# A change to a kernel

A Trainium2 kernel in raw Bass. Each change is traced through the code before it is run; then its result is given, and at the end why.

## The inputs

From the reference program:

~~~python
D_MODEL = 1024
BATCH = 1
SEQ = 1024
DEPTH = 1
D_MIX = D_MODEL
D_REC = D_MIX // 2
N_REC_BLOCKS = 8
REC_BLOCK = D_REC // N_REC_BLOCKS
CONV_WIDTH = 4
RGLRU_C = 8.0
D_ATT = D_MIX - D_REC
HEAD_DIM = 64
N_HEADS = D_ATT // HEAD_DIM
Q_BLOCK = 128
D_IN_PROJ = 2 * D_REC + 3 * D_ATT + N_HEADS
N_EXPERTS = 32
TOP_K = 4
D_EXPERT = D_MODEL
SWIGLU_LIMIT = 7.0
SWIGLU_ALPHA = 1.702
EXPERT_BLOCK = 128
EPS = 1e-6
kernel_name = "hybrid_rglru_fox_moe_layer"
_drawn_inputs = setup_inputs
def setup_inputs(seed: int = 0) -> dict:
    key = jax.random.key(seed)
    ks = jax.random.split(key, 24)
    f32 = jnp.float32
    L = DEPTH
    def nrm(k, shape, scale):
        return jax.random.normal(k, shape, f32) * scale
    a0 = jax.random.uniform(ks[9], (L, D_REC), f32, 0.9, 0.999)
    sig = a0 ** (1.0 / RGLRU_C)
    rg_lambda = jnp.log(sig) - jnp.log1p(-sig)
    return {
        "x": nrm(ks[0], (BATCH, SEQ, D_MODEL), 1.0),
        "ln1_w": 1.0 + nrm(ks[1], (L, D_MODEL), 0.02),
        "w_in": nrm(ks[2], (L, D_MODEL, D_IN_PROJ), D_MODEL ** -0.5),
        "conv_w": nrm(ks[3], (L, CONV_WIDTH, D_REC), CONV_WIDTH ** -0.5),
        "conv_b": nrm(ks[4], (L, D_REC), 0.02),
        "w_rg_a": nrm(ks[5], (L, N_REC_BLOCKS, REC_BLOCK, REC_BLOCK), REC_BLOCK ** -0.5),
        "b_rg_a": nrm(ks[6], (L, D_REC), 0.02),
        "w_rg_i": nrm(ks[7], (L, N_REC_BLOCKS, REC_BLOCK, REC_BLOCK), REC_BLOCK ** -0.5),
        "b_rg_i": nrm(ks[8], (L, D_REC), 0.02),
        "rg_lambda": rg_lambda,
        "b_forget": jax.random.uniform(ks[10], (L, N_HEADS), f32, 1.0, 4.0),
        "q_norm_w": 1.0 + nrm(ks[11], (L, HEAD_DIM), 0.02),
        "k_norm_w": 1.0 + nrm(ks[12], (L, HEAD_DIM), 0.02),
        "rec_out_norm_w": 1.0 + nrm(ks[13], (L, D_REC), 0.02),
        "attn_out_norm_w": 1.0 + nrm(ks[14], (L, D_ATT), 0.02),
        "w_out": nrm(ks[15], (L, D_MIX, D_MODEL), D_MIX ** -0.5),
        "ln2_w": 1.0 + nrm(ks[16], (L, D_MODEL), 0.02),
        "w_router": nrm(ks[17], (L, D_MODEL, N_EXPERTS), D_MODEL ** -0.5),
        "b_router": nrm(ks[18], (L, N_EXPERTS), 0.01),
        "w_gate_up": nrm(ks[19], (L, N_EXPERTS, D_MODEL, 2 * D_EXPERT), D_MODEL ** -0.5),
        "b_gate_up": nrm(ks[20], (L, N_EXPERTS, 2 * D_EXPERT), 0.02),
        "w_down": nrm(ks[21], (L, N_EXPERTS, D_EXPERT, D_MODEL), D_EXPERT ** -0.5),
        "b_down": nrm(ks[22], (L, N_EXPERTS, D_MODEL), 0.02),
    }
def setup_inputs(seed=0):
    import zlib
    import numpy as np
    out = dict(_drawn_inputs(seed))
    spreads = {}
    factors = {'b_rg_a': 4.714,
     'b_rg_i': 4.983,
     'q_norm_w': 2.759,
     'k_norm_w': 2.759,
     'b_gate_up': 6.825,
     'b_down': 7.832}
    for name, (base, spread) in spreads.items():
        noise = np.random.default_rng([zlib.crc32(name.encode()), seed]).standard_normal(out[name].shape)
        drawn = base * np.exp(spread * noise) if base else spread * noise
        out[name] = __import__('jax').numpy.asarray(drawn.astype(out[name].dtype))
    for name, factor in factors.items():
        out[name] = (out[name] * factor).astype(out[name].dtype)
    return out
~~~

## The kernel

This version passes the check below. Parts that the changes do not touch are left out, as marked.

~~~python
from contextlib import ExitStack
import concourse.bass as bass
from concourse import mybir
P = 128
D = 1024
S = 1024
T = S // P
KT = D // P
DR = 512
CT = DR // P
H, HD = 8, 64
TAPS = 4
E_, TOPK = 32, 4
CHUNK = 256
NB = CHUNK // P
# ... lines 16 to 18 left out
EPS = 1e-6
# ... lines 20 to 25 left out
KIB = 1024
# ... lines 27 to 30 left out
        self.eng, self.sem, self.n = eng, sem, 0
# ... lines 32 to 35 left out
def stage_a(nc, m, a):
    with ExitStack() as ctx:
        def at(name, shape, dt, off):
            return nc.alloc_sbuf_tensor_at("A_" + name, shape, dt, offset=m.base + off)
        def sem(name):
            m.done_sems.append(nc.alloc_semaphore(name="A_" + name))
            return m.done_sems[-1]
        def psum(name, shape):
            return ctx.enter_context(nc.psum_tensor("A_" + name, shape, F32))
# ... lines 45 to 56 left out
        gate = at("gate", [P, S], F32, o + 9 * KIB)
        decay = at("decay", [P, S], F32, o + 13 * KIB)
        denom = at("denom", [P, S], F32, o + 17 * KIB)
        rgate = at("rgate", [P, S], F32, o + 21 * KIB)
        igate = at("igate", [P, S], F32, o + 25 * KIB)
# ... lines 62 to 67 stand in the diff
        wf_hi = at("wf_hi", [P, KT, H], F32R, o + 256)
# ... lines 69 to 74 stand in the diff
        f_t = at("f_t", [H, S], F32, 128 * KIB + 28 * KIB + 25 * KIB)
        prm = m.prm
        sm = at("sm", [P, 512], F32, o + 512)
        ln1 = prm[:, 0:8]
        conv_w = prm[:, 8:24].rearrange("p (a c) -> p a c", a=TAPS)
        conv_b = prm[:, 24:28]
        b_a = prm[:, 28:32]
        b_i = prm[:, 32:36]
# ... lines 83 to 88 stand in the diff
        zabs, zexp, zone, zdiff, zmask, zlog = (sm[:, 80 + 64 * i:144 + 64 * i] for i in range(6))
        decay_pos = sm[:, 464:468]
        decay_neg = sm[:, 468:472]
        p_in = [psum(f"p_in{i}", [P, 2, 512]) for i in range(2)]
        p_g = [psum(f"p_g{i}", [P, 2, 512]) for i in range(2)]
# ... lines 94 to 99 left out
        turned, h_hi_s, h_lo_s = sem("turned"), sem("h_hi_s"), sem("h_lo_s")
        whi_s, wlo_s = sem("whi_s"), sem("wlo_s")
        fhi_s, flo_s = sem("fhi_s"), sem("flo_s")
        proj_s = sem("proj_s")
# ... lines 104 to 110 stand in the diff
        dve_step, act_step, pool_step = sem("dve_step"), sem("act_step"), sem("pool_step")
        NW = 20
        def col(n):
            if n < 8:
                return (n // 2) * P + (n % 2) * DR
# ... lines 116 to 130 left out
        def _(pool):
# ... lines 132 to 136 left out
            for row, src in ((40, a.q_norm_w), (41, a.k_norm_w)):
                for half in range(2):
                    pool.dma_start(prm_rows[row:row + 1, half * HD:(half + 1) * HD], src).then_inc(prm_in, 16)
            pool.dma_start(bf[:], a.b_forget[0:1, :].to_broadcast([P, H])).then_inc(prm_in, 16)
            pool.dma_start(wf_st[:], a.w_in[0, :, 5 * DR:5 * DR + H].rearrange("(k p) n -> p k n", p=P)
                           ).then_inc(prm_in, 16)
            step = Chain(pool, pool_step)
            step(pool.memset(m.ident[:], 0.0))
# ... lines 145 to 153 stand in the diff
                                    pattern=[[-1, P]], channel_multiplier=1))
            step(pool.memset(u_pad[:, 0:TAPS], 0.0))
            step(pool.memset(wa[:], 0.0))
            step(pool.memset(wi[:], 0.0))
            pool.memset(sm[:, 480:481], 0.0).then_inc(consts, 1)
            for c in range(CT):
                for half in range(2):
# ... lines 161 to 166 stand in the diff
            step = Chain(act, act_step)
            def split_hi(n):
                act.wait_ge(w_in_s[n % 3], 16 * (n // 3 + 1))
                if n < 16:
                    if n >= 2:
                        act.wait_ge(proj_s, n - 1)
                    act.activation(w_hi[n % 2][:], w_st[n % 3][:], ACT.Copy).then_inc(whi_s, 1)
                else:
                    if n == 16:
                        act.wait_ge(rec_s, CT)
                    act.activation(v_hi[:, :, (n - 16) * P:(n - 15) * P], w_st[n % 3][:], ACT.Copy).then_inc(whi_s, 1)
            def squares(t):
# ... lines 179 to 181 left out
                act.activation(rscale[:], x_rows[:, t, :], ACT.Square, accum_out=ss[:, t:t + 1]).then_inc(squared, 1)
            def root(t):
                act.wait_ge(rstd_pre, t + 1)
                act.activation(rstd[:, t:t + 1], ss[:, t:t + 1], ACT.Sqrt).then_inc(rstd_ok, 1)
            def h_part(g):
                half, k = g // KT, g % KT
                act.wait_ge(turned, g + 1)
                act.activation(h_hi[:, k, half * 512:(half + 1) * 512], p_g[g % 2][:, 0, :], ACT.Copy,
                               scale=ln1[:, k:k + 1]).then_inc(h_hi_s, 1)
# ... lines 191 to 207 left out
            act.activation(wf_hi[:], wf_st[:], ACT.Copy).then_inc(fhi_s, 1)
            def recur(c):
                act.wait_ge(rg_mm, c + 1)
                if c:
                    act.wait_ge(rec_s, c)
                act.activation(rgate[:], p_g[0][:].rearrange("p a b -> p (a b)"), ACT.Sigmoid,
                               bias=b_a[:, c:c + 1]).then_inc(sig_s, 1)
                act.activation(igate[:], p_g[1][:].rearrange("p a b -> p (a b)"), ACT.Sigmoid,
                               bias=b_i[:, c:c + 1]).then_inc(sig_s, 1)
                act.wait_ge(lam_s, 1)
# ... lines 218 to 223 stand in the diff
                act.wait_ge(proj_s, n + 1)
                split_hi(n + 2)
                pin = p_in[n % 2][:].rearrange("p a b -> p (a b)")
                c = n // 2
                if n < 8 and n % 2 == 0:
# ... lines 229 to 231 left out
                    act.activation(u_pad[:, TAPS - 1:TAPS - 1 + S], pin, ACT.Copy).then_inc(u_s, 1)
                    if n == 0:
                        act.wait_ge(f_mm, 1)
                        act.activation(f_t[:], p_g[1][0:H].rearrange("p a b -> p (a b)"), ACT.Copy).then_inc(ft_s, 1)
                        act.wait_ge(lam_abs, 1)
                        act.activation(zexp[:, 0:CT], zabs[:, 0:CT], ACT.Exp, scale=-1.0).then_inc(lam_exp, 1)
                        act.wait_ge(lam_one, 1)
                        act.activation(zlog[:, 0:CT], zone[:, 0:CT], ACT.Ln).then_inc(lam_log, 1)
                    else:
                        recur(c - 1)
                elif n < 8:
                    if c:
                        act.wait_ge(rec_s, c)
                    act.activation(gate[:], pin, ACT.Gelu_apprx_tanh).then_inc(gelu_s, 1)
                else:
                    j = n - 8
                    if j:
# ... lines 249 to 269 stand in the diff
        @block.vector
        def _(dve):
            step = Chain(dve, dve_step)
            def split_lo(n):
# ... lines 274 to 276 left out
                dve.tensor_tensor(lo, w_st[n % 3][:], f32(hi), ALU.subtract).then_inc(wlo_s, 1)
            def log1p_exp(w, turn):
                e, one, diff, mask, log = (q[:, 0:w] for q in (zexp, zone, zdiff, zmask, zlog))
                dve.wait_ge(lam_exp, turn)
                dve.tensor_scalar(one, e, 1.0, None, ALU.add).then_inc(lam_one, 1)
                dve.wait_ge(lam_one, turn)
                step(dve.tensor_scalar(diff, one, -1.0, None, ALU.add))
                step(dve.tensor_scalar(mask, diff, 0.0, None, ALU.is_equal))
                step(dve.tensor_tensor(diff, diff, mask, ALU.add))
                step(dve.reciprocal(diff, diff))
                step(dve.tensor_tensor(diff, diff, e, ALU.mult))
                step(dve.tensor_tensor(mask, mask, e, ALU.mult))
                dve.wait_ge(lam_log, turn)
                step(dve.tensor_tensor(log, log, diff, ALU.mult))
                step(dve.tensor_tensor(log, log, mask, ALU.add))
            def mean(t):
                dve.wait_ge(squared, t + 1)
                step(dve.tensor_scalar(ss[:, t:t + 1], ss[:, t:t + 1], 1.0 / D, EPS, ALU.mult, ALU.add))
                dve.reciprocal(ss[:, t:t + 1], ss[:, t:t + 1]).then_inc(rstd_pre, 1)
# ... lines 296 to 311 left out
            dve.tensor_copy(prm[:], p_g[1][:, 1, 0:50]).then_inc(prm_s, 1)
# ... lines 313 to 325 left out
            dve.tensor_tensor(wf_lo[:], wf_st[:], f32(wf_hi[:]), ALU.subtract).then_inc(flo_s, 1)
            step(dve.tensor_scalar(zdiff[:, 0:CT], lam, -1.0, None, ALU.mult))
            dve.tensor_tensor(zabs[:, 0:CT], zdiff[:, 0:CT], lam, ALU.max).then_inc(lam_abs, 1)
            step(dve.tensor_scalar(z[:, 0:CT], zdiff[:, 0:CT], 0.0, None, ALU.max))
            log1p_exp(CT, 1)
            step(dve.tensor_tensor(z[:, 0:CT], z[:, 0:CT], zlog[:, 0:CT], ALU.add))
# ... lines 332 to 344 stand in the diff
                dve.tensor_tensor(zz, p_g[1][:, 1, 0:T * H].rearrange("p (t h) -> p t h", h=H),
                                  bf[:].unsqueeze(1).to_broadcast([P, T, H]), ALU.add).then_inc(z_s, 1)
            def recur(c):
# ... lines 348 to 358 stand in the diff
                step(dve.tensor_tensor_scan(out=rgate[:], data0=decay[:], data1=igate[:], initial=0.0,
                                            op0=ALU.mult, op1=ALU.add))
                dve.wait_ge(gelu_s, c + 1)
                dve.tensor_tensor(m.rec[:, c, :], rgate[:], gate[:], ALU.mult).then_inc(rec_s, 1)
            for n in range(16):
# ... lines 364 to 380 left out
                        recur(c - 1)
                elif n == 1:
# ... lines 383 to 399 stand in the diff
                pe.matmul(out, hi, xhi, start=first, stop=False)
                pe.matmul(out, hi, xlo, start=False, stop=False)
# ... lines 402 to 404 left out
            pe.transpose(p_g[1][:, 1, 0:50], prm_rows[0:50, :], m.ident[0:50, 0:50]).then_inc(prm_mm, 1)
            def turn(g):
# ... lines 407 to 413 left out
                ins.then_inc(turned, 1)
# ... lines 415 to 418 left out
            def project_all(n):
                pe.wait_ge(wlo_s, n + 1)
                if n >= 2:
                    q = n - 2
                    if q < 8:
# ... lines 424 to 442 stand in the diff
                    pe.wait_ge(z_s, 1)
                else:
                    pe.wait_ge(sig_s, 2 * c)
# ... lines 446 to 450 left out
                ins.then_inc(rg_mm, 1)
# ... lines 452 to 472 left out
            for t in range(T):
                ins = pe.transpose(p_g[1][:, 1, t * H:(t + 1) * H], f_t[:, t * P:(t + 1) * P], m.ident[0:H, 0:H])
            ins.then_inc(f_turned, 1)
            for n in range(2, 16):
                project_all(n)
                if n <= 8 and n % 2 == 0:
# ... lines 479 to 484 stand in the diff
            for t in range(T):
                if t >= 4:
                    pe.wait_ge(v_act, t - 3)
                for k in range(KT):
                    r = slice(t * P, (t + 1) * P)
                    o_ = p_in[(t // 2) % 2][:, t % 2, :]
                    pe.matmul(o_, h_hi[:, k, r], v_hi[:, k, :], start=k == 0, stop=False)
# ... lines 492 to 497 stand in the diff
            return nc.alloc_sbuf_tensor_at("B_" + name, shape, dt, offset=m.base + off)
        def sem(name):
            return ctx.enter_context(nc.semaphore("B_" + name))
        c_key = at("c_key", [P, H, S], F32, 0)
        scores = [at(f"scores{i}", [P, S], F32, (48 + 4 * i) * KIB) for i in range(3)]
        wo_st = at("wo_st", [P, D], F32, 60 * KIB)
        probs_t = [at(f"probs_t{i}", [P, S], F32, (128 + 4 * i) * KIB) for i in range(2)]
        ones = at("ones", [P, 512], F32, 200 * KIB)
# ... lines 506 to 511 stand in the diff
        ones_s, cs_mm, cs_s = sem("ones_s"), sem("cs_mm"), sem("cs_s")
# ... lines 513 to 518 stand in the diff
        NS = len(steps)
        WO_AT = {8 * k + 4: k for k in range(KT)}
# ... lines 521 to 528 left out
        def _(pe):
# ... lines 530 to 538 left out
            pe.wait_ge(cs_s, 2 * H)
# ... lines 540 to 562 left out
            def weigh(n):
# ... lines 564 to 569 left out
                if h == 0 and r >= 2:
                    pe.wait_ge(o_s, r - 1)
# ... lines 572 to 580 left out
                if n:
                    weigh(n - 1)
# ... lines 583 to 588 stand in the diff
                act.wait_ge(neg_s, n + 1)
                act.activation(scores[n % 3][:, 0:L], scores[n % 3][:, 0:L], ACT.Exp, bias=neg_top[:, n:n + 1],
                               accum_out=m.row_sum[:, n:n + 1]).then_inc(exp_s, 1)
                if n % 2 == 0:
# ... lines 593 to 595 left out
                    act.activation(probs_t[n % 2][:, 0:L], p_t[:, 0:L], ACT.Copy).then_inc(turn_act, 1)
                if n in WO_AT:
# ... lines 598 to 603 stand in the diff
            dve.memset(ones[:], 1.0).then_inc(ones_s, 1)
            dve.wait_ge(ones_s, 1)
            for g in range(2 * H):
# ... lines 607 to 610 left out
                dve.tensor_tensor_scan(out=c_key[:, h, half * 512:(half + 1) * 512], data0=ones[:],
                                       data1=p_s[g % 2][:, 0:512],
                                       initial=(c_key[:, h, 511:512] if half else 0.0),
                                       op0=ALU.mult, op1=ALU.add).then_inc(cs_s, 1)
            def subtract(n):
# ... lines 616 to 620 left out
                dve.tensor_tensor_reduce(out=scores[n % 3][:, 0:L], in0=p_s[n % 2][:, 0:L], in1=c_key[:, h, 0:L],
                                         scale=1.0, scalar=-3.0e38, op0=ALU.subtract, op1=ALU.max,
                                         accum_out=top[:, n:n + 1]).then_inc(score_s, 1)
                dve.wait_ge(score_s, n + 1)
                dve.tensor_scalar(neg_top[:, n:n + 1], top[:, n:n + 1], -1.0, None, ALU.mult).then_inc(neg_s, 1)
            def out_rows(r):
                dve.wait_ge(exp_s, H * (r + 1))
# ... lines 628 to 634 left out
            for n in range(NS):
# ... lines 636 to 645 left out
                if n in WO_AT:
                    k = WO_AT[n]
                    dve.wait_ge(wo_hi_s, k + 1)
                    dve.tensor_tensor(m.wo_lo[:, k, :], wo_st[:], f32(m.wo_hi[:, k, :]), ALU.subtract).then_inc(wo_lo_s, 1)
            out_rows(T - 1)
def stage_c(nc, m, a):
    with ExitStack() as ctx:
        def at(name, shape, dt, off):
            return nc.alloc_sbuf_tensor_at("C_" + name, shape, dt, offset=m.base + off)
        def sem(name):
            return ctx.enter_context(nc.semaphore("C_" + name))
        mix_hi = at("mix_hi", [P, 2 * CT, S], F32R, 0)
        mix_lo = at("mix_lo", [P, 2 * CT, S], F32R, 64 * KIB)
        x_res = [at(f"x_res{i}", [P, D], F32, (48 + 4 * i) * KIB) for i in range(2)]
# ... lines 660 to 681 stand in the diff
        dve_step = sem("dve_step")
        block = ctx.enter_context(nc.Block())
        @block.sync
        def _(sp):
# ... lines 686 to 699 left out
            for i in range(2):
                sp.wait_ge(x2_out[i], 16 * (T // 2))
# ... lines 702 to 721 stand in the diff
                act.wait_ge(turned, g + 1)
                act.activation(mix_hi[:, CT + c, half * 512:(half + 1) * 512], p_m[g % 2][:], ACT.Copy,
                               scale=att_w[:, c:c + 1]).then_inc(mix_hi_s, 1)
            for t in range(T):
# ... lines 726 to 732 left out
                act.activation(h2[t % 2][:], x2[t % 2][:], ACT.Square, accum_out=x2_ss[:, t:t + 1]).then_inc(x2_sq, 1)
                act.wait_ge(x2_pre, t + 1)
                act.activation(x2_rs[:, t:t + 1], x2_ss[:, t:t + 1], ACT.Sqrt).then_inc(x2_ok, 1)
# ... lines 736 to 738 left out
                act.activation(h2t[t % 2][:, 0:4, :].rearrange("p k n -> p (k n)"), p_m[0][:], ACT.Copy).then_inc(h2t_s, 1)
                act.activation(h2t[t % 2][:, 4:8, :].rearrange("p k n -> p (k n)"), p_m[1][:], ACT.Copy).then_inc(h2t_s, 1)
# ... lines 741 to 761 stand in the diff
            for g in range(2 * CT):
                c, half = g % CT, g // CT
                r = slice(half * 512, (half + 1) * 512)
                dve.wait_ge(mix_hi_s, CT + g + 1)
                dve.scalar_tensor_tensor(out=mix_lo[:, CT + c, r], in0=p_m[g % 2][:], scalar=att_w[:, c:c + 1],
                                         in1=f32(mix_hi[:, CT + c, r]), op0=ALU.mult, op1=ALU.subtract).then_inc(mix_lo_s, 1)
            dve.wait_ge(in_s, 48)
            def logits(t):
                dve.wait_ge(log_mm, t + 1)
                dve.tensor_tensor(m.logits[:, t, :], p_l[:], br_row[:], ALU.add).then_inc(log_s, 1)
            for t in range(T):
# ... lines 773 to 776 left out
                dve.tensor_tensor(x2[t % 2][:], p_o[t % 2][:], x_res[t % 2][:], ALU.add).then_inc(x2_s, 1)
                dve.wait_ge(x2_sq, t + 1)
                step(dve.tensor_scalar(x2_ss[:, t:t + 1], x2_ss[:, t:t + 1], 1.0 / D, EPS, ALU.mult, ALU.add))
                dve.reciprocal(x2_ss[:, t:t + 1], x2_ss[:, t:t + 1]).then_inc(x2_pre, 1)
                dve.wait_ge(x2_ok, t + 1)
                dve.scalar_tensor_tensor(out=h2[t % 2][:], in0=x2[t % 2][:], scalar=x2_rs[:, t:t + 1], in1=ln2_row[:],
                                         op0=ALU.mult, op1=ALU.mult).then_inc(h2_s, 1)
                if t:
                    logits(t - 1)
# ... lines 786 to 797 stand in the diff
                if g >= 2:
                    pe.wait_ge(mix_lo_s, CT + g - 1)
                for t in range(4):
                    ins = pe.transpose(p_m[g % 2][:, t * P:(t + 1) * P], m.att[:, 4 * half + t, c * P:(c + 1) * P],
                                       m.ident[:])
                ins.then_inc(turned, 1)
            def project(t):
# ... lines 805 to 812 stand in the diff
                    for k in range(2 * CT):
                        o_ = p_o[t % 2][:, w]
# ... lines 815 to 818 left out
            def turn(t):
# ... lines 820 to 822 left out
                else:
                    pe.wait_ge(mix_lo_s, 3 * CT)
# ... lines 825 to 846 left out
def stage_d(nc, m, a):
# ... lines 848 to 851 left out
    with ExitStack() as ctx:
        place = [16 * NSLOT * KIB]
        def at(name, shape, dt):
            n = 4
            for s_ in shape[1:]:
                n *= s_
            off = place[0]
            place[0] += -(-n // 64) * 64
            assert place[0] <= 186 * KIB
            return nc.alloc_sbuf_tensor_at("D_" + name, shape, dt, offset=m.base + off)
        def sem(name):
            return ctx.enter_context(nc.semaphore("D_" + name))
# ... lines 864 to 904 left out
        def _(pool):
# ... lines 906 to 912 left out
            step(pool.affine_select(out=tri[:], in_=ones_b[:], compare_op=ALU.is_gt, fill=0.0, base=0,
                                    pattern=[[1, P]], channel_multiplier=-1))
# ... lines 915 to 1037 left out
def stage_e(nc, m, a, fast):
# ... lines 1039 to 1044 left out
    NG = 8
# ... lines 1046 to 1053 left out
    with ExitStack() as ctx:
        def at(name, shape, dt, off):
            return nc.alloc_sbuf_tensor_at(tag + "_" + name, shape, dt, offset=m.base + off)
        def sem(name):
            return ctx.enter_context(nc.semaphore(tag + "_" + name))
# ... lines 1059 to 1070 left out
        rows = at("rows", [P, NB, D], F32, 144 * KIB)
# ... lines 1072 to 1085 left out
        p_g, p_u, p_d, p_t = ([ctx.enter_context(nc.psum_tensor(f"{tag}_{n}{i}", [P, 2, 256], F32)) for i in range(2)]
                              for n in ("p_g", "p_u", "p_d", "p_t"))
        w_in = m.w_in if fast else [sem(f"w_in{i}") for i in range(NSLOT)]
        hi_s, lo_s, gu_mm, d_mm = sem("hi_s"), sem("lo_s"), sem("gu_mm"), sem("d_mm")
        gate_s, up_s, yt_s, y_rows_s = sem("gate_s"), sem("up_s"), sem("yt_s"), sem("y_rows_s")
        sig_s, prod_s, a_s = sem("sig_s"), sem("prod_s"), sem("a_s")
# ... lines 1092 to 1224 left out
        def _(act):
# ... lines 1226 to 1234 left out
            def y_part(i, j, nb):
# ... lines 1236 to 1239 left out
                for b in range(nb):
                    ins = act.activation(y_rows[:, b, j * CW:(j + 1) * CW], p_t[j % 2][:, b, :], ACT.Copy,
                                         scale=gates[:, b:b + 1])
# ... lines 1243 to 1287 left out
        def _(dve):
            def split_lo(k, c):
                dve.wait_ge(hi_s, k)
                dve.scalar_tensor_tensor(out=w_lo[c % RI][:], in0=staged(c % NG), scalar=SW, in1=w_hi[c % RI][:],
                                         op0=ALU.mult, op1=ALU.subtract,
                                         accum_out=total[:, c % NG:c % NG + 1]).then_inc(lo_s, 1)
# ... lines 1294 to 1483 left out
def stage_f(nc, m, a):
    with ExitStack() as ctx:
        R = 3
        def at(name, shape, dt, off):
            return nc.alloc_sbuf_tensor_at("F_" + name, shape, dt, offset=m.base + off)
        def sem(name):
            return ctx.enter_context(nc.semaphore("F_" + name))
# ... lines 1491 to 1512 left out
        def _(dve):
            step = Chain(dve, step_s)
            for t in range(T):
# ... lines 1516 to 1519 left out
                dve.tensor_tensor(q[:, 0, :], q[:, 0, :], q[:, 4, :], ALU.add).then_inc(sum_s, 1)
class Memory:
    pass
def build(nc, a, stages="ABCDEF"):
    m = Memory()
    m.done_sems = []
    m.base = -(-nc.sbuf_base // 64) * 64
    def at(name, shape, dt, off):
        return nc.alloc_sbuf_tensor_at(name, shape, dt, offset=m.base + off)
    m.qk = at("qk", [P, 2 * CT, S], F32, 64 * KIB)
    m.v = at("v", [P, T, DR], F32, 96 * KIB)
    m.rec = at("rec", [P, CT, S], F32, 112 * KIB)
    m.att = at("att", [P, T, DR], F32, 32 * KIB)
    m.wo_hi = at("wo_hi", [P, KT, D], F32R, 136 * KIB)
    m.wo_lo = at("wo_lo", [P, KT, D], F32R, 168 * KIB)
# ... lines 1535 to 1541 stand in the diff
    m.prm = at("prm", [P, 50], F32, o + 2560)
    m.logits = at("logits", [P, T, E_], F32, 202 * KIB)
    m.x2_d = nc.dram_tensor("x2_rows", (S, D), F32).ap()
    m.expert_d = nc.dram_tensor("expert_rows", (TOPK * S, D), F32).ap()
# ... lines 1546 to 1553 left out
    m.bounds = at("bounds", [1, NV], I32, o + 5 * KIB)
    m.n_items = m.bounds[:, NV - 1:NV]
# ... lines 1556 to 1561 stand in the diff
        with nc.Block():
            pass
# ... lines 1564 to 1595 left out
~~~

## The check

Each version is built for the chip and then run in the instruction-level simulator with its race detector on. The run must end, and the outputs must be finite and agree with the reference within bounds. A version can fail by a data race, a semaphore race, a deadlock, NaN or inf, wrong values, a read of memory that it has not written, or a refusal by the build. The simulator fills memory that was never written with NaN and refuses most reads of bytes that still belong to an earlier tile. The race detector takes semaphore waits and drains, with what follows from them, as order. Queue order serves between TensorE's matmuls and transposes, except in the row-tile case below; on another engine it does not order a compute instruction's write after an earlier compute instruction's read, whatever the distance. It also counts as data races, when nothing orders them, two engines on one PSUM bank and 32-partition quadrant, reads included; two matmuls from different row tiles of one tiling mode into one bank and quadrant; and two Pool instructions in which different Q7 cores both read or both write the same 16 partitions, the cores being counted from each operand's start partition. A wait on an engine's compute instruction covers its earlier compute instructions. Most reads of SBUF or PSUM bytes last written under another tensor's name are refused, padding included.

## Change 1, to the kernel above

~~~diff
--- before.py
+++ after.py
@@ -62,6 +62,7 @@
         o += 32 * KIB
         square = at("square", [P, S], F32, o)
         conv = [square, conv_odd]
+        NR = 4 * CT
         rscale = at("rscale", [P, S], F32, o + 4 * KIB)
         o += 8 * KIB
         wf_st = at("wf_st", [P, KT, H], F32, o)
@@ -69,6 +70,10 @@
         wf_lo = at("wf_lo", [P, KT, H], F32R, o + 512)
         wa = at("wa", [P, CT, P], F32, o + 1024)
         wi = at("wi", [P, CT, P], F32, o + 3072)
+        rs_b = at("rs_b", [3 * 32, S], BF16, o + 1024)
+        head_rows = at("head_rows", [3 * 32, 2 * CT, P], BF16, o + 3072)
+        rs = at("rs", [NR, S], F32, 140 * KIB)
+        rec_sq, rec_rs = denom, rscale
         o += 5 * KIB
         prm_rows = at("prm_rows", [P, P], F32, 188 * KIB)
         bf = at("bf", [P, H], F32, o)
@@ -83,6 +88,7 @@
         lam = prm[:, 36:40]
         qn = prm[:, 40:41]
         kn = prm[:, 41:42]
+        rec_w = prm[:, 42:46]
         ss = sm[:, 0:8]
         rstd = sm[:, 8:16]
         z = sm[:, 16:80]
@@ -104,7 +110,9 @@
         u_s, conv_s, gelu_s = sem("u_s"), sem("conv_s"), sem("gelu_s")
         rg_mm, sig_s, tanh_s, var_s, sqrt_s, rec_s = (sem(n) for n in
                                                       ("rg_mm", "sig_s", "tanh_s", "var_s", "sqrt_s", "rec_s"))
-        qk_s, ms_mm, ms_s, rs_s, qkn_s = (sem(n) for n in ("qk_s", "ms_mm", "ms_s", "rs_s", "qkn_s"))
+        qk_s, sq_s, ms_mm, ms_s, rs_s, qkn_s = (sem(n) for n in ("qk_s", "sq_s", "ms_mm", "ms_s", "rs_s", "qkn_s"))
+        tables, hi_s, mid_s, rest_s, rs_mm = (sem(n) for n in ("tables", "hi_s", "mid_s", "rest_s", "rs_mm"))
+        rec_sq_s, rec_mm, rec_ms, rec_root = (sem(n) for n in ("rec_sq_s", "rec_mm", "rec_ms", "rec_root"))
         v_mm, v_act, f_mm, ft_s, f_turned, z_s = (sem(n) for n in ("v_mm", "v_act", "f_mm", "ft_s", "f_turned", "z_s"))
         lam_abs, lam_exp, lam_one, lam_log, lam_s = (sem(n) for n in
                                                      ("lam_abs", "lam_exp", "lam_one", "lam_log", "lam_s"))
@@ -145,9 +153,9 @@
             step(pool.affine_select(out=m.ident[:], in_=m.ident[:], compare_op=ALU.not_equal, fill=1.0, base=0,
                                     pattern=[[-1, P]], channel_multiplier=1))
             step(pool.tensor_copy(m.ident_b[:], m.ident[:]))
-            step(pool.memset(m.head_ones[:], 0.0))
-            step(pool.memset(m.head_ones[0:HD, 0:HD], 1.0 / HD))
-            step(pool.memset(m.head_ones[HD:P, HD:P], 1.0 / HD))
+            step(pool.memset(m.head_cols[:], 0.0))
+            step(pool.memset(m.head_cols[0:HD, NR - 2:NR - 1], 1.0 / HD))
+            step(pool.memset(m.head_cols[HD:P, NR - 1:NR], 1.0 / HD))
             step(pool.memset(m.rec_ones[:], 1.0 / DR))
             step(pool.memset(m.mask_b[:], 0.0))
             step(pool.affine_select(out=m.mask_b[:], in_=m.mask_b[:], compare_op=ALU.is_ge, fill=-1e30, base=0,
@@ -161,6 +169,16 @@
                     lo, hi = half * HD, (half + 1) * HD
                     pool.dma_start(wa[lo:hi, c, lo:hi], a.w_rg_a[0, 2 * c + half]).then_inc(wblk_in, 16)
                     pool.dma_start(wi[lo:hi, c, lo:hi], a.w_rg_i[0, 2 * c + half]).then_inc(wblk_in, 16)
+            pool.wait_ge(rg_mm, CT)
+            step(pool.memset(rs_b[:], 0.0))
+            step(pool.memset(head_rows[:], 0.0))
+            for q in range(3):
+                rows = head_rows[32 * q:32 * (q + 1)].rearrange("p j (h c) -> p (j h) c", h=2)
+                ins = pool.affine_select(out=rows, in_=rows, compare_op=ALU.not_equal, fill=1.0, base=0,
+                                         pattern=[[-1, NR], [0, HD]], channel_multiplier=1)
+                if q < 2:
+                    step(ins)
+            ins.then_inc(tables, 1)
         N_PRM = 14 * 16
         @block.scalar
         def _(act):
@@ -218,6 +236,7 @@
                 act.wait_ge(sig_s, 2 * c + 1)
                 step(act.activation(decay[:], rgate[:], ACT.Exp, scale=decay_neg[:, c:c + 1]))
                 act.activation(rgate[:], rgate[:], ACT.Tanh, scale=decay_pos[:, c:c + 1]).then_inc(tanh_s, 1)
+                act.activation(denom[:], decay[:], ACT.Square).then_inc(tanh_s, 1)
                 act.wait_ge(var_s, c + 1)
                 act.activation(denom[:], denom[:], ACT.Sqrt).then_inc(sqrt_s, 1)
             for n in range(16):
@@ -249,21 +268,32 @@
                         act.wait_ge(ms_mm, j)
                     act.activation(m.qk[:, j, :], pin, ACT.Copy).then_inc(qk_s, 1)
                     act.wait_ge(qk_s, j + 1)
-                    act.activation(square[:], m.qk[:, j, :], ACT.Square).then_inc(act_step, 1)
-                    step.n += 1
+                    act.activation(square[:], m.qk[:, j, :], ACT.Square).then_inc(sq_s, 1)
                     if j == 0:
                         recur(CT - 1)
-                    else:
-                        act.wait_ge(ms_s, j)
-                        act.activation(rscale[:], rscale[:], ACT.Sqrt).then_inc(rs_s, 1)
+                    elif j <= CT:
+                        act.wait_ge(rec_s, j)
+                        if j > 1:
+                            act.wait_ge(rec_mm, j - 1)
+                        act.activation(rec_sq[:], m.rec[:, j - 1, :], ACT.Square).then_inc(rec_sq_s, 1)
+                    if j == 1:
+                        act.wait_ge(lam_abs, 2)
+                        act.activation(zexp, zabs, ACT.Exp, scale=-1.0).then_inc(lam_exp, 1)
+                    elif j == 2:
+                        act.wait_ge(lam_one, 2)
+                        act.activation(zlog, zone, ACT.Ln).then_inc(lam_log, 1)
+                    elif j == 6:
+                        act.wait_ge(rec_ms, 1)
+                        act.activation(rec_rs[:], rec_rs[:], ACT.Sqrt).then_inc(rec_root, 1)
             for n in (18, 19):
                 split_hi(n)
-            act.wait_ge(ms_s, 8)
-            act.activation(rscale[:], rscale[:], ACT.Sqrt).then_inc(rs_s, 1)
-            act.wait_ge(lam_abs, 2)
-            act.activation(zexp, zabs, ACT.Exp, scale=-1.0).then_inc(lam_exp, 1)
-            act.wait_ge(lam_one, 2)
-            act.activation(zlog, zone, ACT.Ln).then_inc(lam_log, 1)
+            act.wait_ge(tables, 1)
+            act.wait_ge(ms_s, 1)
+            act.activation(rs[:], rs[:], ACT.Sqrt).then_inc(rs_s, 1)
+            act.wait_ge(rs_s, 1)
+            act.activation(rs_b[0:NR, :], rs[:], ACT.Copy).then_inc(hi_s, 1)
+            act.wait_ge(rest_s, 1)
+            act.activation(rs_b[32:32 + NR, :], rs[:], ACT.Copy).then_inc(mid_s, 1)
             for t in range(T):
                 act.wait_ge(v_mm, t + 1)
                 act.activation(m.v[:, t, :], p_in[(t // 2) % 2][:, t % 2, :], ACT.Copy).then_inc(v_act, 1)
@@ -332,13 +362,10 @@
             step(dve.tensor_scalar(decay_pos, z[:, 0:CT], 8.0, None, ALU.mult))
             dve.tensor_scalar(decay_neg, z[:, 0:CT], -8.0, None, ALU.mult).then_inc(lam_s, 1)
             def norm_qk(j):
-                dve.wait_ge(ms_mm, j + 1)
-                step(dve.tensor_scalar(rscale[:], p_g[0][:].rearrange("p a b -> p (a b)"), EPS, None, ALU.add))
-                dve.reciprocal(rscale[:], rscale[:]).then_inc(ms_s, 1)
-                dve.wait_ge(rs_s, j + 1)
-                dve.wait_ge(qk_s, j + 1)
-                step(dve.scalar_tensor_tensor(out=m.qk[:, j, :], in0=m.qk[:, j, :], scalar=(qn if j < 4 else kn),
-                                              in1=rscale[:], op0=ALU.mult, op1=ALU.mult))
+                dve.wait_ge(rs_mm, j + 1)
+                dve.scalar_tensor_tensor(out=m.qk[:, j, :], in0=m.qk[:, j, :], scalar=(qn if j < 4 else kn),
+                                         in1=p_g[(j + 1) % 2][:].rearrange("p a b -> p (a b)"),
+                                         op0=ALU.mult, op1=ALU.mult).then_inc(qkn_s, 1)
             def forget():
                 dve.wait_ge(f_turned, 1)
                 zz = z.rearrange("p (t h) -> p t h", h=H)
@@ -348,11 +375,9 @@
                 dve.wait_ge(sig_s, 2 * c + 2)
                 dve.wait_ge(conv_s, c + 1)
                 step(dve.tensor_tensor(igate[:], igate[:], conv[c % 2][:], ALU.mult))
-                dve.wait_ge(tanh_s, c + 1)
-                step(dve.tensor_scalar(denom[:], rgate[:], 1.0, None, ALU.add))
-                step(dve.reciprocal(denom[:], denom[:]))
-                dve.scalar_tensor_tensor(out=denom[:], in0=rgate[:], scalar=2.0, in1=denom[:],
-                                         op0=ALU.mult, op1=ALU.mult).then_inc(var_s, 1)
+                dve.wait_ge(tanh_s, 2 * c + 2)
+                dve.scalar_tensor_tensor(out=denom[:], in0=denom[:], scalar=1.0, in1=rgate[:],
+                                         op0=ALU.add, op1=ALU.mult).then_inc(var_s, 1)
                 dve.wait_ge(sqrt_s, c + 1)
                 step(dve.tensor_tensor(igate[:], igate[:], denom[:], ALU.mult))
                 dve.wait_ge(act_step, c + 1)
@@ -383,17 +408,33 @@
                     forget()
                 elif n == 8:
                     recur(CT - 1)
-                elif n > 8:
-                    norm_qk(n - 9)
+                    dve.wait_ge(z_s, 1)
+                    step(dve.tensor_scalar(zdiff, z, -1.0, None, ALU.mult))
+                    dve.tensor_tensor(zabs, zdiff, z, ALU.max).then_inc(lam_abs, 1)
+                    step(dve.tensor_scalar(z, z, 0.0, None, ALU.min))
+                elif n == 10:
+                    log1p_exp(T * H, 2)
+                    step(dve.tensor_tensor(m.logf[:], z, zlog, ALU.subtract))
+                elif n == 13:
+                    dve.wait_ge(rec_mm, CT)
+                    step(dve.tensor_scalar(rec_rs[:], p_g[1][:].rearrange("p a b -> p (a b)"), EPS, None, ALU.add))
+                    dve.reciprocal(rec_rs[:], rec_rs[:]).then_inc(rec_ms, 1)
+                elif n == 15:
+                    dve.wait_ge(rec_root, 1)
+                    for c in range(CT):
+                        step(dve.scalar_tensor_tensor(out=m.rec[:, c, :], in0=m.rec[:, c, :], scalar=rec_w[:, c:c + 1],
+                                                      in1=rec_rs[:], op0=ALU.mult, op1=ALU.mult))
             split_lo(18)
             split_lo(19)
-            norm_qk(7)
-            dve.wait_ge(z_s, 1)
-            step(dve.tensor_scalar(zdiff, z, -1.0, None, ALU.mult))
-            dve.tensor_tensor(zabs, zdiff, z, ALU.max).then_inc(lam_abs, 1)
-            step(dve.tensor_scalar(z, z, 0.0, None, ALU.min))
-            log1p_exp(T * H, 2)
-            step(dve.tensor_tensor(m.logf[:], z, zlog, ALU.subtract))
+            dve.wait_ge(ms_mm, 2 * CT)
+            step(dve.tensor_scalar(rs[:], p_g[0][0:NR].rearrange("p a b -> p (a b)"), EPS, None, ALU.add))
+            dve.reciprocal(rs[:], rs[:]).then_inc(ms_s, 1)
+            dve.wait_ge(hi_s, 1)
+            dve.tensor_tensor(rs[:], rs[:], rs_b[0:NR, :], ALU.subtract).then_inc(rest_s, 1)
+            dve.wait_ge(mid_s, 1)
+            dve.tensor_tensor(rs_b[64:64 + NR, :], rs[:], rs_b[32:32 + NR, :], ALU.subtract).then_inc(rest_s, 1)
+            for j in range(2 * CT):
+                norm_qk(j)
         @block.tensor
         def _(pe):
             def three(out, hi, lo, xhi, xlo, first, last):
@@ -424,19 +465,34 @@
                         pe.wait_ge(u_s if q % 2 == 0 else gelu_s, q // 2 + 1)
                     else:
                         pe.wait_ge(qk_s, q - 7)
-                        pe.wait_ge(act_step, CT + q - 7)
                 for half in range(2):
                     for k in range(KT):
                         ins = project(n, half, k)
                 ins.then_inc(proj_s, 1)
             def mean_squares(j):
-                pe.wait_ge(act_step, CT + j + 1)
-                if j:
-                    pe.wait_ge(ms_s, j)
+                pe.wait_ge(sq_s, j + 1)
+                if j == 0:
+                    pe.wait_ge(sig_s, 2 * CT)
                 for half in range(2):
-                    ins = pe.matmul(p_g[0][:, half, :], m.head_ones[:], square[:, half * 512:(half + 1) * 512],
-                                    start=True, stop=True)
+                    ins = pe.matmul(p_g[0][0:NR, half, :], m.head_cols[:, NR - 2 - 2 * j:2 * NR - 2 - 2 * j],
+                                    square[:, half * 512:(half + 1) * 512], start=j == 0, stop=j == 2 * CT - 1)
                 ins.then_inc(ms_mm, 1)
+            def rec_squares(c):
+                pe.wait_ge(rec_sq_s, c + 1)
+                for half in range(2):
+                    ins = pe.matmul(p_g[1][:, half, :], m.rec_ones[:], rec_sq[:, half * 512:(half + 1) * 512],
+                                    start=c == 0, stop=c == CT - 1)
+                ins.then_inc(rec_mm, 1)
+            def spread_root(j):
+                if j == 0:
+                    pe.wait_ge(rest_s, 2)
+                    pe.wait_ge(rec_ms, 1)
+                if j >= 2:
+                    pe.wait_ge(qkn_s, j - 1)
+                for half in range(2):
+                    ins = pe.matmul(p_g[(j + 1) % 2][:, half, :], head_rows[:, j, :],
+                                    rs_b[:, half * 512:(half + 1) * 512], start=True, stop=True)
+                ins.then_inc(rs_mm, 1)
             def gates(c):
                 if c == 0:
                     pe.wait_ge(wblk_in, 16 * 4 * CT)
@@ -479,6 +535,8 @@
                     gates(n // 2 - 1)
                 if n > 8:
                     mean_squares(n - 9)
+                if 10 <= n < 10 + CT:
+                    rec_squares(n - 10)
             mean_squares(7)
             pe.wait_ge(wlo_s, NW)
             pe.wait_ge(qk_s, 8)
@@ -492,6 +550,9 @@
                     pe.matmul(o_, h_hi[:, k, r], v_lo[:, k, :], start=False, stop=False)
                     ins = pe.matmul(o_, h_lo[:, k, r], v_hi[:, k, :], start=False, stop=k == KT - 1)
                 ins.then_inc(v_mm, 1)
+                if 3 <= t < 7:
+                    spread_root(2 * t - 6)
+                    spread_root(2 * t - 5)
 def stage_b(nc, m, a):
     with ExitStack() as ctx:
         def at(name, shape, dt, off):
@@ -506,6 +567,7 @@
         top = at("top", [P, T * H], F32, 202 * KIB)
         neg_top = at("neg_top", [P, T * H], F32, 202 * KIB + 256)
         row_inv = at("row_inv", [P, T * H], F32, 202 * KIB + 512)
+        bin_ = at("bin", [P, DR], BF16, 202 * KIB + 768)
         p_s = [ctx.enter_context(nc.psum_tensor(f"B_p_s{i}", [P, S], F32)) for i in range(2)]
         p_t = ctx.enter_context(nc.psum_tensor("B_p_t", [P, S], F32))
         p_o = [ctx.enter_context(nc.psum_tensor(f"B_p_o{i}", [P, DR], F32)) for i in range(2)]
@@ -513,6 +575,7 @@
         score_mm, score_s, neg_s, exp_s = sem("score_mm"), sem("score_s"), sem("neg_s"), sem("exp_s")
         turn_mm, turn_act, turn_dve, pv_mm = sem("turn_mm"), sem("turn_act"), sem("turn_dve"), sem("pv_mm")
         o_s, wo_in, wo_hi_s, wo_lo_s = sem("o_s"), sem("wo_in"), sem("wo_hi_s"), sem("wo_lo_s")
+        att_sq = sem("att_sq")
         dve_step = sem("dve_step")
         order = list(range(T - 1, -1, -1))
         steps = [(i, h) for i in order for h in range(H)]
@@ -583,6 +646,12 @@
             weigh(NS - 1)
         @block.scalar
         def _(act):
+            def row_squares(r):
+                act.wait_ge(o_s, r + 1)
+                if r:
+                    act.wait_ge(att_sq, r)
+                act.activation(bin_[:], m.att[:, order[r], :], ACT.Square,
+                               accum_out=m.att_ss[:, order[r]:order[r] + 1]).then_inc(att_sq, 1)
             for n in range(NS):
                 i, h = steps[n]
                 L = P * (i + 1)
@@ -598,6 +667,9 @@
                     k = WO_AT[n]
                     act.wait_ge(wo_in, 16 * (k + 1))
                     act.activation(m.wo_hi[:, k, :], wo_st[:], ACT.Copy).then_inc(wo_hi_s, 1)
+                if h == 5 and n // H:
+                    row_squares(n // H - 1)
+            row_squares(T - 1)
         @block.vector
         def _(dve):
             step = Chain(dve, dve_step)
@@ -660,22 +732,19 @@
         ln2_row = at("ln2_row", [P, D], F32, 56 * KIB)
         w_router = at("w_router", [P, KT, E_], F32, 60 * KIB)
         br_row = at("br_row", [P, E_], F32, 61 * KIB)
-        bin_ = at("bin", [P, DR], F32, 62 * KIB)
         h2t = [at(f"h2t{i}", [P, KT, P], F32, (96 + 4 * i) * KIB) for i in range(2)]
         x2 = [at(f"x2{i}", [P, D], F32, (104 + 4 * i) * KIB) for i in range(2)]
         h2 = [at(f"h2{i}", [P, D], F32, (128 + 4 * i) * KIB) for i in range(2)]
-        rec_sq = at("rec_sq", [P, S], F32, 104 * KIB)
-        rec_rs = at("rec_rs", [P, S], F32, 108 * KIB)
         sm = at("sm", [P, 64], F32, 200 * KIB)
-        att_ss, att_rs, x2_ss, x2_rs = (sm[:, 8 * i:8 * i + 8] for i in range(4))
-        rec_w, att_w = m.prm[:, 42:46], m.prm[:, 46:50]
+        att_ss = m.att_ss[:]
+        att_rs, x2_ss, x2_rs = (sm[:, 8 * i:8 * i + 8] for i in range(3))
+        att_w = m.prm[:, 46:50]
         p_m = [ctx.enter_context(nc.psum_tensor(f"C_p_m{i}", [P, 512], F32)) for i in range(2)]
         p_o = [ctx.enter_context(nc.psum_tensor(f"C_p_o{i}", [P, D], F32)) for i in range(2)]
         p_l = ctx.enter_context(nc.psum_tensor("C_p_l", [P, E_], F32))
         in_s, x_in = sem("in_s"), [sem(f"x_in{i}") for i in range(2)]
-        att_sq, att_pre, att_ok, att_n = sem("att_sq"), sem("att_pre"), sem("att_ok"), sem("att_n")
-        sq_s, ms_mm, rs_pre, rs_ok = sem("sq_s"), sem("ms_mm"), sem("rs_pre"), sem("rs_ok")
-        rec_n, mix_hi_s, mix_lo_s, turned = sem("rec_n"), sem("mix_hi_s"), sem("mix_lo_s"), sem("turned")
+        att_pre, att_ok, att_n = sem("att_pre"), sem("att_ok"), sem("att_n")
+        mix_hi_s, mix_lo_s, turned = sem("mix_hi_s"), sem("mix_lo_s"), sem("turned")
         out_mm, x2_s, x2_sq, x2_pre, x2_ok = (sem(n) for n in ("out_mm", "x2_s", "x2_sq", "x2_pre", "x2_ok"))
         h2_s, h2_mm, h2t_s, log_mm, log_s = (sem(n) for n in ("h2_s", "h2_mm", "h2t_s", "log_mm", "log_s"))
         x2_out, h2_out = [sem(f"x2_out{i}") for i in range(2)], [sem(f"h2_out{i}") for i in range(2)]
@@ -702,20 +771,9 @@
                 sp.wait_ge(h2_out[i], 16 * (T // 2))
         @block.scalar
         def _(act):
-            for t in range(T):
-                if t:
-                    act.wait_ge(att_sq, t)
-                act.activation(bin_[:], m.att[:, t, :], ACT.Square, accum_out=att_ss[:, t:t + 1]).then_inc(att_sq, 1)
-            for c in range(CT):
-                if c:
-                    act.wait_ge(ms_mm, c)
-                act.activation(rec_sq[:], m.rec[:, c, :], ACT.Square).then_inc(sq_s, 1)
             act.wait_ge(att_pre, 1)
             act.activation(att_rs, att_ss, ACT.Sqrt).then_inc(att_ok, 1)
-            act.wait_ge(rs_pre, 2)
-            act.activation(rec_rs[:], rec_rs[:], ACT.Sqrt).then_inc(rs_ok, 1)
             for g in range(CT):
-                act.wait_ge(rec_n, g + 1)
                 act.activation(mix_hi[:, g, :], m.rec[:, g, :], ACT.Copy).then_inc(mix_hi_s, 1)
             for g in range(2 * CT):
                 c, half = g % CT, g // CT
@@ -741,21 +799,11 @@
         @block.vector
         def _(dve):
             step = Chain(dve, dve_step)
-            dve.wait_ge(att_sq, T)
             step(dve.tensor_scalar(att_ss, att_ss, 1.0 / DR, EPS, ALU.mult, ALU.add))
             dve.reciprocal(att_ss, att_ss).then_inc(att_pre, 1)
             dve.wait_ge(att_ok, 1)
             for t in range(T):
                 dve.tensor_scalar(m.att[:, t, :], m.att[:, t, :], att_rs[:, t:t + 1], None, ALU.mult).then_inc(att_n, 1)
-            dve.wait_ge(ms_mm, CT)
-            for half in range(2):
-                r = slice(half * 512, (half + 1) * 512)
-                step(dve.tensor_scalar(rec_rs[:, r], p_o[0][:, r], EPS, None, ALU.add))
-                dve.reciprocal(rec_rs[:, r], rec_rs[:, r]).then_inc(rs_pre, 1)
-            dve.wait_ge(rs_ok, 1)
-            for c in range(CT):
-                dve.scalar_tensor_tensor(out=m.rec[:, c, :], in0=m.rec[:, c, :], scalar=rec_w[:, c:c + 1],
-                                         in1=rec_rs[:], op0=ALU.mult, op1=ALU.mult).then_inc(rec_n, 1)
             for c in range(CT):
                 dve.wait_ge(mix_hi_s, c + 1)
                 dve.tensor_tensor(mix_lo[:, c, :], m.rec[:, c, :], f32(mix_hi[:, c, :]), ALU.subtract).then_inc(mix_lo_s, 1)
@@ -786,12 +834,6 @@
             logits(T - 1)
         @block.tensor
         def _(pe):
-            for c in range(CT):
-                pe.wait_ge(sq_s, c + 1)
-                for half in range(2):
-                    r = slice(half * 512, (half + 1) * 512)
-                    ins = pe.matmul(p_o[0][:, r], m.rec_ones[:], rec_sq[:, r], start=c == 0, stop=c == CT - 1)
-                ins.then_inc(ms_mm, 1)
             for g in range(2 * CT):
                 c, half = g % CT, g // CT
                 pe.wait_ge(att_n, 4 * half + 4)
@@ -805,8 +847,6 @@
                 pe.wait_ge(mix_lo_s, 3 * CT if t >= 4 else 2 * CT)
                 if t >= 2:
                     pe.wait_ge(x2_s, t - 1)
-                else:
-                    pe.wait_ge(rs_pre, 2)
                 r = slice(t * P, (t + 1) * P)
                 for half in range(2):
                     w = slice(half * 512, (half + 1) * 512)
@@ -1535,7 +1575,7 @@
     o = 204 * KIB
     m.ident = at("ident", [P, P], F32, o)
     m.ident_b = at("ident_b", [P, P], BF16, o + 512)
-    m.head_ones = at("head_ones", [P, P], F32, o + 768)
+    m.head_cols = at("head_cols", [P, 8 * CT - 2], F32, o + 768)
     m.rec_ones = at("rec_ones", [P, P], F32, o + 1280)
     m.mask_b = at("mask_b", [P, P], BF16, o + 1792)
     m.logf = at("logf", [P, T * H], F32, o + 2048)
@@ -1556,6 +1596,7 @@
     m.n_redo = at("n_redo", [1, 1], I32, o + 5 * KIB + 64)
     o = 204 * KIB
     m.row_sum = at("row_sum", [P, T * H], F32, o + 2304)
+    m.att_ss = at("att_ss", [P, T], F32, o + 2816)
     if "A" in stages:
         stage_a(nc, m, a)
         nc.clear_and_free_semaphores(m.done_sems)
~~~

### Trace

1. Hunks in order.
   - Stage A layout: `rs_b` and `head_rows` (BF16, 96 partitions) overlie `wa` and `wi`; `rs` is [16, S] at 140 KiB; `rec_sq, rec_rs = denom, rscale`. `rec_w` and new semaphores are added.
   - Pool: `head_ones` becomes `head_cols` [P, 30]; tables are built after `rg_mm` reaches CT.
   - ACT: `denom` gets Square(decay); `sq_s` replaces the second use of `act_step`; rec squares, softplus and the rec root move into the loop; `rs` is split into three BF16 parts.
   - DVE: `norm_qk` reads PSUM; the rec norm moves to n=13 and n=15; the `rs` split closes the stream.
   - PE: `mean_squares` accumulates into `p_g[0][0:16]`; `rec_squares` uses `p_g[1]`; `spread_root` uses both.
   - Stage B: `bin_` and `row_squares`. Stage C: the rec norm and att squares are removed. Build: `head_cols`, `att_ss`.

2. Tables. `rs_b` takes 1024*2 = 2048 B at o+1024, and `head_rows` takes 8*128*2 = 2048 B at o+3072. These equal `wa` and `wi` exactly. `pool.wait_ge(rg_mm, CT)` follows the last `gates`, which reads `wa` and `wi`. Both memsets are stepped and fill all 96 partitions under the new names. The view is [32, 16, 64], with value p - (2j+h), so row p of each group gets ones at head p, and rows 16 to 31 stay 0. The first two selects are stepped and the last raises `tables`. This closes.

3. Head sums. The column window is `14-2j : 30-2j`: j=0 is 14:30 (ones land in output rows 0, 1), j=3 is 8:24 (rows 6, 7), j=7 is 0:16 (rows 14, 15). Only j=0 starts the group. Could something clear `p_g[0]` meanwhile? The last `gates` runs at n=8, `rec_squares` uses `p_g[1]`, and V uses `p_in`. At j=0 the wait `sig_s, 2 * CT` covers the ACT reads. `square` is rewritten only after `ms_mm, j`. This closes.

4. Denominator. With a = exp(-x), 1-a² equals (1+a²)·tanh(x), which is `(denom + 1) * rgate`. `tanh_s` rises twice per c, so DVE waits for 2, 4, 6, 8. `act_step` now rises once per printed `recur`, matching `c + 1`. The values are right.

5. `rec_sq` is `denom`. Who else still reads `denom` when ACT writes it at j=1? DVE `recur(3)` runs at n=8: it waits `sqrt_s` 4, then `igate = igate * denom`, then the scan, then `rec_s` 4. ACT at j=1 waits only `act.wait_ge(rec_s, j)`, that is 1, before `act.activation(rec_sq[:], ...)`.

6. Is there an indirect order for step 5? ACT at n=9 waits `proj_s` 10. `project_all(9)` needs `wlo_s` 10 and `gelu_s` 4. The two splits after the DVE loop are 18 and 19, so the sixteen trips before them appear to run two ahead, which puts split 9 at n=7, before `recur(3)`. `ms_mm` 1 needs `sq_s` 1 and `sig_s` 8, both from ACT. `lam_abs` 2 is waited on only after the rec square. The DVE loop head and `project` are left out, but no printed wait orders this write after the DVE read of `denom`. This is a data race on the printed lines.

7. Later rec accesses. At j=2 to 4 the square waits `rec_mm, j - 1`, so PE reads are covered. At n=13 DVE waits `rec_mm` 4. ACT's root at j=6 waits `rec_ms`, and DVE at n=15 waits `rec_root`. PE raises `rec_mm` 4 at n=13 from the square of ACT's n=12, so no cycle appears. The softplus chain is DVE n=8, ACT j=1, DVE n=10, ACT j=2, DVE n=10; this also closes.

8. `rs` at 140 KiB. Its earlier tenant is left out. DVE writes it after `ms_mm` 8, which follows `project_all(15)`, so PE uses of a projection buffer there would be finished. No finding.

9. The split of `rs`. ACT waits `tables`, then `ms_s`, takes the root, waits `rs_s`, and writes `rs_b[0:16]`. DVE forms `rs - rs_b[0:NR]`: both inputs start at partition 0, so this is legal. ACT waits `rest_s` 1 and copies to `rs_b[32:48]`. DVE waits `mid_s` and issues `dve.tensor_tensor(rs_b[64:64 + NR, :], rs[:], rs_b[32:32 + NR, :], ALU.subtract)`.

10. Are that instruction's operands legal? `rs` is [NR, S], allocated from partition 0, in quadrant 0. `rs_b[32:48]` starts at partition 32, in quadrant 1. Both are SBUF tensor inputs of one `tensor_tensor`. The Trainium skill's VectorE page says the compiler back end compares the start partitions of a `tensor_tensor`'s SBUF inputs and refuses the instruction, NCC_IBIR297, when they differ. Here 0 differs from 32 on every build. The output at 64 is not part of that comparison. The waits around it bear on the hang the same page describes, but do not change the operands.

11. Spreading. `spread_root(0)` waits `rest_s` 2 and `rec_ms` 1, which free `p_g[0]` and `p_g[1]` from their DVE reads. For j >= 2, `qkn_s, j - 1` covers the bank reader: j=2 reuses `p_g[1]` after norm 0, and j=7 reuses `p_g[0]` after norm 5. Calls fall at t=3 to 6, giving j=0 to 7. DVE reads `p_g[(j + 1) % 2]`, which matches. K=96 with both operands BF16 is consistent.

12. Stage B. `bin_` takes 1024 B from 202 KiB + 768, after `row_inv` ends there. `row_squares(r)` waits `o_s, r + 1` and, for r > 0, `att_sq, r`. `att_ss` at o+2816 clears `prm`, which ends at o+2760. The eight columns are all written before stage C. In stage C the removed `rec_n`, `rs_pre` and `ms_mm` waits leave with their producers; `p_o[0]` has no earlier user in C.

13. Weighing. Two faults stand. The subtract of step 10 has inputs at partitions 0 and 32; the refusal is independent of schedule and precedes any run. The `denom` write of step 5 would be a race in the simulator if the build let the kernel through. The build comes first, so the forecast is a refusal for mismatched input partitions, with the data race as the second candidate.

Verdict before the run: the build refuses it (chance of passing: 10 in 100).

### Result

The version failed with a data race.

~~~text
RaceCondition: Single-core race (core 0)
WRITE(A_denom_88) without proper synchronization with prior op READ(A_denom_88) which is DVE instruction #104, but this WRITE is only synchronized with DVE instructions through #103.
Prior Instruction I-742 : DVE TensorTensor wait:S[A_sqrt_s]>=4 out=[dt.float32@A_igate_90_set:[[1024, 128], [1, 1024]]] in=[dt.float32@A_igate_90_set:[[1024, 128], [1, 1024]], dt.float32@A_denom_88_set:[[1024, 128], [1, 1024]]] op=AluOpType.mult  update:S[A_dve_step]++1
Current Instruction I-428 : ACT Activation wait:S[A_rec_s]>=1 out=[dt.float32@A_denom_88_set:[[1024, 128], [1, 1024]]] in=[dt.float32@rec_51_set:[[4096, 128], [1, 1024]], 0, 1, 0] func=ActivationFunctionType.Square  update:S[A_rec_sq_s]++1
~~~

## Trying a fix

Steps 5 and 6 found this fault: I-428 is the ACT `rec_sq` square, holding `A_rec_s` 1; I-742 is DVE's `igate * denom`, instruction #104, after `A_sqrt_s` 4. The write is ordered only through #103. The square needs `rec_s` at CT, which DVE raises after that read.

~~~diff
--- before.py
+++ after.py
@@ -273,5 +273,5 @@
                         recur(CT - 1)
                     elif j <= CT:
-                        act.wait_ge(rec_s, j)
+                        act.wait_ge(rec_s, CT)
                         if j > 1:
                             act.wait_ge(rec_mm, j - 1)
~~~

`rec_s` 4 follows DVE's last read of `denom`, so the square is ordered behind it. DVE `recur(3)` needs `sig_s` 8, `tanh_s` 8 and `sqrt_s` 4, all raised by ACT at j=0, so no cycle appears on printed lines. The run reached the simulator, so step 10's refusal did not stop it there. The left-out tenant of 140 KiB and the place of `out_rows` in stage B remain the risks. Chance of passing: 83 in 100.

The patched version passed the check.

The run confirms the wait: the patched version passes the check, though it was not run on a chip. The patch cures the race. It gives up any overlap of the first rec square with the rest of DVE `recur(3)`. At j = 2 to 4 the count is already reached, so those waits add no order; a wait at j = 1 alone would do. The two risks named over left-out lines did not show.

## Why change 1 failed

The rule comes from the check: a write must be ordered after an earlier read on another engine by semaphore waits or drains, or by what follows from them, and a wait on an engine's compute instruction covers its earlier compute instructions. Before the change, on the printed lines, ACT wrote `denom` only as the Sqrt inside `recur`, behind `var_s`, and nothing printed wrote it after the last channel.

The Trainium skill calls unsynchronised access to the same memory a real hazard, so a chip is exposed too. Whether ACT would overtake DVE there was not run.

The trace in hindsight. Steps 5 and 6 reached the exact pair, with the right instructions and the wait value 1. Step 13 then ranked it second, behind step 10.

Step 10 took `dve.tensor_tensor(rs_b[64:64 + NR, :], rs[:], rs_b[32:32 + NR, :], ALU.subtract)`, with inputs at partitions 0 and 32, for one that the build would refuse, and step 13 made that a standing fault and the forecast. Both assumed without checking that the check's build applies the refusal NCC_IBIR297 that the VectorE page ascribes to the compiler back end. The failing version reached the race detector, and the patched version passes with that line in place. The check therefore does not apply that refusal to this line.

Step 10 also left the page's hang unworked. The subtract raises `rest_s` to 2, `spread_root(0)` waits `rest_s, 2`, and the next DVE instruction waits `rs_mm, 1`. A wait that follows from the subtract thus lies between, so the hang clause does not apply.

The race, which no printed wait closed, deserved first place. Step 1 is also wrong that the `rs` split closes the DVE stream: the eight `norm_qk` calls follow it.

To carry over. When a change gives a buffer a second use under a new alias, check that a wait, direct or through others, orders the first new write after the last readers of the old use. A count that matches the new loop's own index covers the new input and need not cover those readers.
